# A change to a kernel

A Trainium2 kernel in Tile. Each change is traced through the code before it is run; then its result is given, and at the end why.

## The inputs

From the reference program:

~~~python
D_MODEL = 1024
BATCH = 1
SEQ = 512
DEPTH = 1
HEAD_DIM = 64
NSA_HEADS = 8
NSA_KV = 2
SWA_HEADS = 8
SWA_KV = 1
CMP_STRIDE = 16
CMP_LEN = 2 * CMP_STRIDE
CMP_HIDDEN = 256
SEL_LEN = 64
SEL_TOPN = 16
SEL_LOCAL = 2
NSA_WINDOW = 512
SWA_WINDOW = 128
Q_BLOCK = 128
D_FF = 2816
ROPE_THETA = 10000.0
RMS_EPS = 1e-6
FFN_HALF = 0.5
NEG_INF = -1e30
FORCE = 1e9
NSA_Q_W = NSA_HEADS * HEAD_DIM
NSA_KV_W = NSA_KV * HEAD_DIM
NSA_GATE_W = 3 * NSA_HEADS
SWA_Q_W = SWA_HEADS * HEAD_DIM
SWA_KV_W = SWA_KV * HEAD_DIM
IN_WIDTHS = (NSA_Q_W, NSA_KV_W, NSA_KV_W, NSA_KV_W, NSA_KV_W, NSA_KV_W, NSA_KV_W, NSA_GATE_W,
             SWA_Q_W, SWA_KV_W, SWA_KV_W, D_MODEL, D_MODEL)
kernel_name = 'hybrid_nsa_swa_sink_macaron'
_drawn_inputs = setup_inputs
def setup_inputs(seed: int = 0) -> dict:
    key = jax.random.key(seed)
    ks = jax.random.split(key, 24)
    f32 = jnp.float32
    def w(k, shape, fan_in):
        return jax.random.normal(k, shape, f32) * fan_in ** -0.5
    def gain(k, shape):
        return 1.0 + 0.02 * jax.random.normal(k, shape, f32)
    w_in_width = sum(IN_WIDTHS)
    return {
        'x': jax.random.normal(ks[0], (BATCH, SEQ, D_MODEL), f32),
        'positions': jnp.broadcast_to(jnp.arange(SEQ, dtype=jnp.int32), (BATCH, SEQ)),
        'norm_ffn1': gain(ks[1], (DEPTH, D_MODEL)),
        'ffn1_gate': w(ks[2], (DEPTH, D_MODEL, D_FF), D_MODEL),
        'ffn1_up': w(ks[3], (DEPTH, D_MODEL, D_FF), D_MODEL),
        'ffn1_down': w(ks[4], (DEPTH, D_FF, D_MODEL), D_FF),
        'norm_mix': gain(ks[5], (DEPTH, D_MODEL)),
        'w_in': w(ks[6], (DEPTH, D_MODEL, w_in_width), D_MODEL),
        'cmp_pe_k': 0.1 * jax.random.normal(ks[7], (DEPTH, CMP_LEN, HEAD_DIM), f32),
        'cmp_k_w1': w(ks[8], (DEPTH, CMP_LEN * HEAD_DIM, CMP_HIDDEN), CMP_LEN * HEAD_DIM),
        'cmp_k_w2': w(ks[9], (DEPTH, CMP_HIDDEN, HEAD_DIM), CMP_HIDDEN),
        'cmp_pe_v': 0.1 * jax.random.normal(ks[10], (DEPTH, CMP_LEN, HEAD_DIM), f32),
        'cmp_v_w1': w(ks[11], (DEPTH, CMP_LEN * HEAD_DIM, CMP_HIDDEN), CMP_LEN * HEAD_DIM),
        'cmp_v_w2': w(ks[12], (DEPTH, CMP_HIDDEN, HEAD_DIM), CMP_HIDDEN),
        'swa_sinks': jax.random.normal(ks[13], (DEPTH, SWA_HEADS), f32),
        'w_branch_a': w(ks[14], (DEPTH, NSA_Q_W, D_MODEL), NSA_Q_W),
        'w_branch_b': w(ks[15], (DEPTH, SWA_Q_W, D_MODEL), SWA_Q_W),
        'w_out': w(ks[16], (DEPTH, D_MODEL, D_MODEL), D_MODEL),
        'norm_ffn2': gain(ks[17], (DEPTH, D_MODEL)),
        'ffn2_gate': w(ks[18], (DEPTH, D_MODEL, D_FF), D_MODEL),
        'ffn2_up': w(ks[19], (DEPTH, D_MODEL, D_FF), D_MODEL),
        'ffn2_down': w(ks[20], (DEPTH, D_FF, D_MODEL), D_FF),
        'norm_final': gain(ks[21], (D_MODEL,)),
    }
def setup_inputs(seed=0):
    import zlib
    import numpy as np
    out = dict(_drawn_inputs(seed))
    spreads = {}
    factors = {'norm_ffn1': 6.123,
     'norm_mix': 8.0,
     'cmp_pe_k': 8.0,
     'cmp_pe_v': 21.508,
     'swa_sinks': 64.0,
     'norm_ffn2': 7.318,
     'norm_final': 7.504}
    for name, (base, spread) in spreads.items():
        noise = np.random.default_rng([zlib.crc32(name.encode()), seed]).standard_normal(out[name].shape)
        drawn = base * np.exp(spread * noise) if base else spread * noise
        out[name] = jnp.asarray(drawn.astype(out[name].dtype))
    for name, factor in factors.items():
        out[name] = (out[name] * factor).astype(out[name].dtype)
    return out
~~~

## The kernel

This version passes the check below. Parts that the changes do not touch are left out, as marked.

~~~python
import math
from contextlib import ExitStack
import concourse.bass as bass
import concourse.tile as tile
from concourse import mybir
from concourse._compat import with_exitstack
F32 = mybir.dt.float32
F32R = mybir.dt.float32r
I32 = mybir.dt.int32
AF = mybir.ActivationFunctionType
OP = mybir.AluOpType
AX = mybir.AxisListType
S = 512
D = 1024
KD = D // 128
# ... lines 16 to 31 left out
FOUR_ORDER = 1, 5, 6, 3, 7, 2, 4
LAST_ROWS = 0, 1, 4, 5, 2, 3
LAST_ORDER = 0, 1, 4, 5, 2, 3
# ... lines 35 to 41 left out
    for _ in range(3):
# ... lines 43 to 50 left out
def f32(ap):
    return ap.bitcast(F32)
class Weights:
# ... lines 54 to 58 left out
        self.raw_pool = ctx.enter_context(tc.tile_pool(name="wraw", bufs=self.RAW))
        pool = ctx.enter_context(tc.tile_pool(name="wring", bufs=1))
        self.hi = pool.tile([128, self.SLOTS, 8, 128], F32R, name="whi")
        self.lo = pool.tile([128, self.SLOTS, 8, 128], F32R, name="wlo")
# ... lines 63 to 65 left out
        self.raw = []
# ... lines 67 to 79 left out
        raw, out = {}, {}
# ... lines 81 to 112 left out
            t = (self.raw_pool if n_raw < self.RAW else self.more).tile([128, 8, 128], F32, name="raw")
# ... lines 114 to 116 left out
    def place(self, i):
        s = i % self.SLOTS
        return self.apart[i] if i in self.apart else (self.hi[:, s], self.lo[:, s])
# ... lines 120 to 122 left out
        hi, lo = (w[:, k0:k1] for w in self.place(i))
        engine.tensor_tensor(lo, self.raw[i][:, k0:k1], f32(hi), op=OP.subtract)
    def split(self, i, k0, k1):
        self.high(i, k0, k1)
        self.low(i, k0, k1, self.nc.vector)
    def prep(self, n):
        while self.prepped <= n and self.prepped < len(self.blocks):
            i = self.prepped
            self.load(i + self.RAW + self.more_bufs - 1)
            self.split(i, 0, self.blocks[i][1])
            self.prepped += 1
# ... lines 134 to 143 left out
    def next(self):
        i = self.pos
        self.prep(i + self.AHEAD)
        self.pos += 1
        return self.place(i)
# ... lines 149 to 155 left out
def flat(t):
    return t.rearrange("p a b -> p (a b)")
# ... lines 158 to 209 left out
        self.at, self.count, self.where = [0.0] * n, 0, {}
# ... lines 211 to 215 left out
        self.at[i] = NEVER
    def give(self, key, at):
        self.at[self.where.pop(key)] = at
class Task:
    def __init__(self, us, emit, take, give, rank):
        self.us, self.emit, self.take, self.give, self.rank = us, emit, take, give, rank
        self.left, self.next, self.after, self.ready, self.sources = 0, [], [], 0.0, []
class Schedule:
# ... lines 224 to 229 left out
    def add(self, us, emit, after=(), take=(), give=(), rank=0):
# ... lines 231 to 256 left out
    def run(self):
        ready = [t for t in self.tasks if t.left == 0]
        for _ in self.tasks:
# ... lines 260 to 269 left out
            _, t, e, end = best
# ... lines 271 to 287 left out
def layer(ctx, tc, a, out):
# ... lines 289 to 294 left out
    psum = ctx.enter_context(tc.tile_pool(name="psum", bufs=2, space=bass.MemoryType.PSUM))
    W = Weights(tc, ctx)
    ctx.enter_context(tc.manual_schedule())
    turn = [0]
    def acc(filler=True):
        turn[0] += 1
        return psum.tile([128, 512], F32, name="acc" if filler else ("acc", "o", "s")[turn[0] % 3])
    def tbank(dtype=F32):
        return psum.tile([128, 4, 128], dtype, name="tp")
    def pool(name, bufs=1, side="left"):
        return tc.tile_pool(name=name, bufs=bufs, side=side, reuse_waits="tile")
    def mm(out, lhsT, rhs, start, stop):
        tensor.matmul(out, lhsT, rhs, start=start, stop=stop)
    def split(hi, lo, src):
        scalar.copy(hi, src)
        vector.tensor_tensor(lo, src, f32(hi), op=OP.subtract)
# ... lines 311 to 349 left out
    def half(n, what, kh, f, nf):
# ... lines 351 to 376 left out
    def plan_ffn(n, begun=0, rows=()):
        lo, hi = UNITS.get(n, (0, 0))
        for (f0, f1), tiles in zip(THIRDS, TILES if n == 2 else THIRDS):
# ... lines 380 to 400 left out
            for d in range(KD):
                W.plan(cols(a[f"ffn{n}_down"], D, f0 * 128, f1 - f0, d * 128, 128), f1 - f0)
    def plan_in(c0, n, early=False):
        for c in range(c0, c0 + n, 128):
            W.plan(cols(a["w_in"], WIN, 0, KD, c, 128), KD, early)
# ... lines 406 to 425 left out
    for d in range(KD):
# ... lines 427 to 430 left out
    for d in range(KD):
        W.plan(cols(a["w_out"], D, 0, KD, d * 128, 128), KD)
    plan_ffn(2, rows=[THIRDS[2][0] + j for j in LAST_ROWS])
    uh = main.tile([128, KD, S], F32R, name="uh")
    ul = main.tile([128, KD, S], F32R, name="ul")
    G = main.tile([128, 16, S], F32R, name="G")
    sqacc = main.tile([128, S], F32, name="sqacc")
    r_b = main.tile([128, S], F32, name="r_b")
# ... lines 439 to 444 left out
    gpsimd.affine_select(ident, ones, pattern=[[-1, 128]], compare_op=OP.is_equal, fill=0.0, base=0,
# ... lines 446 to 460 left out
    def build_masks():
        gpsimd.memset(mask_n, 0.0)
        gpsimd.affine_select(mask_n, mask_n, pattern=[[-1, 512]], compare_op=OP.is_ge, fill=BIG, base=384,
                             channel_multiplier=1)
        gpsimd.memset(mask_s, 0.0)
        gpsimd.affine_select(mask_s, mask_s, pattern=[[-1, 256]], compare_op=OP.is_ge, fill=BIG, base=128,
                             channel_multiplier=1)
        gpsimd.affine_select(mask_s, mask_s, pattern=[[1, 256]], compare_op=OP.is_gt, fill=BIG, base=0,
                             channel_multiplier=-1)
        gpsimd.memset(mask_c, 0.0)
        gpsimd.affine_select(mask_c, mask_c, pattern=[[128, 4], [-16, 32]], compare_op=OP.is_ge, fill=BIG,
                             base=-31, channel_multiplier=1)
        gpsimd.affine_select(seen, ones[:, :1], pattern=[[0, 1]], compare_op=OP.is_ge, fill=0.0, base=-31,
# ... lines 474 to 483 left out
    def rope_tables(p, inv, pc):
# ... lines 485 to 492 left out
        def times_rounded(dst, src, by):
            vector.tensor_scalar(dst, src, by, MAGIC, op0=OP.mult, op1=OP.add)
            vector.tensor_scalar(dst, dst, MAGIC, None, op0=OP.subtract)
        def less(dst, f, part, src):
            vector.scalar_tensor_tensor(dst, f, -part, src, op0=OP.mult, op1=OP.add)
        yield
# ... lines 499 to 502 left out
        yield
        for part in TWO_PI_PARTS:
            less(ang, k, part, ang)
        yield
        for part, c in zip(TWO_PI_PARTS, WRAP_PARTS):
# ... lines 508 to 510 left out
            yield
# ... lines 512 to 514 left out
        yield
# ... lines 516 to 523 left out
    def norm_in(d, norm):
        g = gains[:, norm, d:d + 1]
        scalar.activation(uh[:, d], h[:, d], AF.Identity, scale=g)
        vector.scalar_tensor_tensor(ul[:, d], h[:, d], g, f32(uh[:, d]), op0=OP.mult, op1=OP.subtract)
        square(d)
    square_tag = ["z"]
    def square(d):
        if d == 0:
            scalar.activation(sqacc, h[:, d], AF.Square)
        else:
            sq = temp.tile([128, S], F32, name=square_tag[0])
            scalar.activation(sq, h[:, d], AF.Square)
            gpsimd.tensor_tensor(sqacc, sqacc, sq, op=OP.add)
    def norm_col():
        ps = tbank()
        for t in range(4):
            mm(ps[:, 0, t:t + 1], sqacc[:, t * 128:(t + 1) * 128], ones[:, :1], True, True)
        return col_of(ps[:, 0, :4])
    def col_of(sums):
        v = temp.tile([128, 4], F32, name="nv", bufs=1)
        vector.tensor_scalar(v, sums, 1.0 / D, EPS, op0=OP.mult, op1=OP.add)
        y = temp.tile([128, 4], F32, name="ny", bufs=1)
        gpsimd.tensor_tensor(y, v, mhalf, op=OP.pow)
        b = temp.tile([128, 4], F32, name="nb", bufs=1)
# ... lines 548 to 550 left out
        col = temp.tile([128, 4], F32, name="rcol", bufs=1)
        vector.tensor_tensor(col, y, b, op=OP.mult)
        return col
    def norm_rows(col):
        dg = sqacc.rearrange("p (t c) -> p t c", t=4)
        for t in range(4):
            vector.tensor_scalar(dg[:, t], ident, col[:, t:t + 1], None, op0=OP.mult)
        ps = tbank()
        for t in range(4):
            mm(ps[:, t], ones, dg[:, t], True, True)
        scalar.copy(r_b, flat(ps))
# ... lines 562 to 568 stand in the diff
            mm(ps, wl[:, k], xh(k), False, k == n - 1)
    u_in = (lambda k: uh[:, k]), (lambda k: ul[:, k])
    g_in = (lambda k: G[:, k]), (lambda k: G[:, 8 + k])
    def swiglu(pg, pu, j):
        z = temp.tile([128, S], F32, name="z")
        vector.tensor_tensor(z, pg, r_b, op=OP.mult)
        s = temp.tile([128, S], F32, name="s")
        scalar.activation(s, z, AF.Silu)
        t = temp.tile([128, S], F32, name="t")
        vector.tensor_tensor(t, pu, r_b, op=OP.mult)
        g = temp.tile([128, S], F32, name="g")
        vector.tensor_tensor(g, s, t, op=OP.mult)
        split(G[:, j], G[:, 8 + j], g)
    both = {}
    def sums_of_u(n, k):
        g1, g2 = gains[:, n, k:k + 1], gains[:, n, 4 + k:5 + k]
        (h11, h12), (h21, h22) = ((h[:, d, :256], h[:, d, 256:]) for d in (k, 4 + k))
        b, p, q = (temp.tile([128, 2, 256], F32, name=name) for name in "zst")
        scalar.activation(b[:, 0], h12, AF.Identity, scale=g1)
        scalar.activation(b[:, 1], h22, AF.Identity, scale=g2)
        vector.scalar_tensor_tensor(p[:, 0], h11, g1, b[:, 0], op0=OP.mult, op1=OP.subtract)
        vector.tensor_tensor(p[:, 1], b[:, 1], p[:, 0], op=OP.add)
        vector.tensor_tensor(q[:, 0], b[:, 0], b[:, 1], op=OP.subtract)
        vector.scalar_tensor_tensor(q[:, 1], h21, g2, p[:, 1], op0=OP.mult, op1=OP.subtract)
        for i, x in ((0, p), (2, q)):
            split(both["hi"][:, k, i:i + 2], both["lo"][:, k, i:i + 2], x)
# ... lines 595 to 600 left out
    later, owed = [], []
    def settle(todo):
        for x in todo:
            x()
        todo.clear()
    def unit(j):
        banks = {n: psum.tile([128, 2, 256], F32, name=n) for n in ("acc", "o", "s")}
        home = {1: "acc", 2: "acc", 5: "s", 3: "s", 6: "o", 7: "o", 4: "o"}
        r0, r1 = (r_b[:, None, c:c + 256].to_broadcast([128, 2, 256]) for c in (0, 256))
        p = sqacc.rearrange("p (a c) -> p a c", a=2)
        u, w, z, t = (temp.tile([128, 2, 256], F32, name=name) for name in "stzg")
        tt = vector.tensor_tensor
        def gated(s, x, i):
            tt(x, s, x, op=OP.mult)
            hi, lo = (G[:, b:b + 2, i * 256:i * 256 + 256] for b in (j, 8 + j))
            later.append(lambda: scalar.copy(hi, x))
            owed.append(lambda: tt(lo, x, f32(hi), op=OP.subtract))
        def silu(x):
            later.append(lambda: scalar.activation(x, x, AF.Silu))
        for m in PRODUCTS:
            wh, wl = W.next()
            settle(later)
            xh, xl = right(m)
            ps = banks[home[m]]
            new = m in (1, 5, 6)
            for k in range(4):
                for i in range(2):
                    o, n = ps[:, i], 2 * k + i
                    for step, (a_, x) in enumerate(((wh, xh), (wh, xl), (wl, xh))):
                        tensor.matmul(o, a_[:, n], x(k), start=new and n == step == 0, stop=n == 7 and step == 2,
                                      skip_group_check=True)
            if m == 1:
                settle(owed)
# ... lines 634 to 636 left out
            if m == 5:
                tt(w, p, ps, op=OP.subtract)
# ... lines 639 to 644 left out
            if m == 3:
                tt(u, ps, u, op=OP.subtract)
# ... lines 647 to 653 left out
    def ffn(after, begun, side, sums, early):
        norm = {}
        def col():
            norm["col"] = col_of(sums)
        def rows():
            norm_rows(norm["col"])
            for j, b in enumerate(begun):
                swiglu(*b, j)
        lo, hi = UNITS[1]
        adds = unit_sums(1)
        for third, (f0, f1) in enumerate(THIRDS):
            f = f0 + (len(begun) if f0 == 0 else 0)
            while f < f1:
                if lo <= f < hi:
# ... lines 668 to 671 left out
                    if f > lo + 2:
                        next(early, None)
                    continue
                first = f == len(begun)
                pg = acc(False)
                mm3(pg, W.next(), u_in, KD, col if first else None)
                pu = acc(False)
                mm3(pu, W.next(), u_in, KD, rows if first else None)
                swiglu(pg, pu, f - f0)
                f += 1
                if third == 0:
                    if f == 8:
                        sums_of_u(0, 0)
                    next(side, None)
                    for _ in range(6):
                        next(adds, None)
                else:
                    next(early, None)
                    next(side, None)
            settle(later)
            settle(owed)
            for d in range(KD):
                po = acc(False)
                mm3(po, W.next(), g_in, f1 - f0)
                if third == 2 and d < KD - 1:
                    W.prep(W.pos + W.AHEAD)
                vector.scalar_tensor_tensor(h[:, d], po, 0.5, h[:, d], op0=OP.mult, op1=OP.add)
                if third == 0:
                    if d < 3:
                        sums_of_u(0, d + 1)
                    next(side, None)
                if third == 1 and d in (0, 2, 4, 6, 7):
                    next(early, None)
                if third == 2:
                    after(d)
        for g in (adds, side, early):
            for _ in g:
                pass
    hd = tc.dram_tile([KD, 128, S], F32, name="hd")
    with pool("h1") as h_pool, pool("temp1", 2) as temp, pool("tables") as tables, ExitStack() as starting:
        start = starting.enter_context(pool("start"))
        h = h_pool.tile([128, KD, S], F32, name="h")
        x = start.tile([128, 4, D], F32, name="x")
        rows = tables.tile([128, 128], F32, name="rows")
        posi = tables.tile([128, 128], I32, name="posi")
        w_in0 = start.tile([128, KD, 2, 256], F32, name="w_in0")
        nc.scalar.dma_start(rows[0:8], dram(a["norm_ffn1"], 0, [[128, 8], [1, 128]]))
        nc.scalar.dma_start(w_in0[:, 0:1, 0], cols(a["ffn1_gate"], DFF, 0, 1, 0, 256))
        scalar.copy(mhalf[:, 3:4], mhalf[:, 2:3])
        for d0, d1 in ((0, 1), (1, 2), (2, 4), (4, 6), (6, 8)):
            nc.sync.dma_start(x[:, :, d0 * 128:d1 * 128],
                              dram(a["x"], d0 * 128, [[D, 128], [128 * D, 4], [1, (d1 - d0) * 128]]))
            for i, n in enumerate(("ffn1_gate", "ffn1_up")):
# ... lines 725 to 727 left out
        def load_rest():
            for i, n in enumerate(("norm_mix", "norm_ffn2", "norm_final")):
                nc.sync.dma_start(rows[8 * i + 8:8 * i + 16], dram(a[n], 0, [[128, 8], [1, 128]]))
# ... lines 731 to 765 left out
        def begin(pairs, k, parts=range(3)):
# ... lines 767 to 785 left out
        for pairs, d in ((PAIRS[:2], 6), (PAIRS[:2], 7), (PAIRS[2:], 6), (PAIRS[2:], 7)):
# ... lines 787 to 806 left out
            both["hi"], both["lo"] = (sums_pool.tile([128, 4, 4, 256], F32R, name=n) for n in ("bhi", "blo"))
# ... lines 808 to 814 left out
    with ExitStack() as mixing:
        temp = mixing.enter_context(pool("temp2", 2))
# ... lines 817 to 842 left out
        def heads(ps, n=64):
# ... lines 844 to 852 left out
        hi, lo = W.next_pair()
        kcv_ps = [psum.tile([128, 512], F32, name=n)[:, None, :256] for n in "ooss"]
        for k in range(KD):
            for t in range(4):
                o, ts = kcv_ps[t][:, 0], slice(t * 128, t * 128 + 128)
# ... lines 858 to 860 left out
            if k == 3:
                col = norm_col()
# ... lines 863 to 879 left out
        def task(engines, emit, after=(), **kw):
# ... lines 881 to 910 left out
        def take_blocks(n):
            first = pos[0]
# ... lines 913 to 921 left out
        class Bank:
            def get(self, name, dtype=F32, shape=(128, 512)):
                if not hasattr(self, "ps"):
                    self.ps = psum.tile(list(shape), dtype, name=name)
                return self.ps
        def project(done):
            first, hi, lo = take_blocks(2)
            for t0 in (0, 2):
                b = Bank()
                for t in range(2):
                    ts = slice((t0 + t) * 128, (t0 + t) * 128 + 128)
# ... lines 933 to 955 left out
        def rope_tasks(src, t0, nt, nh, key, x, give=()):
# ... lines 957 to 961 left out
            x2 = task(either(us), lambda e: engine[e].tensor_tensor(r.o, r.o, r.b, op=OP.add), (x,), rank=-1)
# ... lines 963 to 1009 left out
        def q_done(slot0, wait=()):
            def done(t0, ps, b, x):
                key = slot0, t0
                r, _, x2 = rope_tasks(lambda: heads(ps()), t0, 2, 4, key, x, [(r_acc, b)])
# ... lines 1014 to 1018 left out
                lo = task(either(0.6), lambda e: engine[e].tensor_tensor(s.ql[..., 64:128], r.o, f32(s.ql[..., 0:64]),
# ... lines 1020 to 1063 left out
        def compress_in(ix):
            out = []
            for g in range(2):
# ... lines 1067 to 1075 left out
                def add(bank=bank, s=s):
# ... lines 1077 to 1079 left out
                    for par in range(2):
                        rows = slice(par * 64, par * 64 + 64)
# ... lines 1082 to 1093 left out
        def compress(ix, r, ins):
            b = Bank()
            first, hi, lo = take_blocks(2)
# ... lines 1097 to 1113 left out
            def sums():
                ps = bank.get("tp", F32, (128, 4, 128))
                for c in range(2):
                    mm(ps[:, c, 0:64], hid[:, c * 128:c * 128 + 128], s2, True, True)
# ... lines 1118 to 1168 left out
        def gate_early(d):
            first, hi, lo = take_blocks(1)
# ... lines 1171 to 1302 left out
        def attend(units):
            s_last = t_last = v_last = None
            for n, u in enumerate(units):
                ring = {2: r_pc, 3: r_pw}.get(u.ty, r_p)
                per = 4 if u.n <= 128 else 2 if u.n <= 256 else 1
                rank = n
                cs = []
                for h0 in range(0, 4, per):
                    hs = list(range(h0, h0 + per))
                    b = Bank()
                    first = h0 == 0
                    def s_emit(u=u, hs=hs, b=b, first=first):
                        if first:
# ... lines 1316 to 1319 left out
                    if first and u.ty < 2:
                        u.order = nsa_count[0]
                        nsa_count[0] += 1
                        after += {0: swa_turns, 1: p_free, 2: kcv_turns}.get(u.order, [])
                    s_last = task(("pe", pe_us), s_emit, after, rank=rank,
                                  take=[(r_s, b)] + ([(ring, u)] if first else []))
# ... lines 1326 to 1336 left out
                    cs.append(x)
                w = 32 if u.ty == 2 else 128
                for kb in range(u.nb):
                    b = Bank()
                    p = Turned()
                    def t_emit(u=u, kb=kb, b=b, w=w):
                        ps = b.get("tp", F32, (128, 4, 128))
                        for hd in range(4):
                            tensor.transpose(ps[:w, hd], u.p[:, hd, kb * w:kb * w + w], ident)
                    t_last = task(("pe", 0.45), t_emit, (t_last, *cs), rank=rank, take=[(r_tp, b)],
                                  give=[(ring, u)] if kb == u.nb - 1 else ())
                    if u.ty == 3 and kb == u.nb - 1:
                        swa_turns.append(t_last)
                    def high(b=b, p=p, w=w):
# ... lines 1351 to 1354 left out
                        scalar.copy(p.hi, flat(b.ps)[:w])
                    def low(b=b, p=p, w=w):
                        vector.tensor_tensor(p.lo, flat(b.ps)[:w], f32(p.hi), op=OP.subtract)
                    hi = task(("act", 0.59), high, (t_last,), rank=rank, take=[(r_pt, p)])
                    lo = task(("dve", 0.69), low, (hi,), rank=rank, give=[(r_tp, b)])
                    def value(u=u, kb=kb, p=p):
                        o = u.o.get("o")
                        if u.ty == 2:
                            mm(o, u.v(kb), p.both, False, True)
                            return
                        mm(o, u.v(kb), p.hi, kb == 0 and u.first, False)
                        mm(o, u.v(kb), p.lo, False, kb == u.nb - 1 and u.last)
                    v_last = task(("pe", 0.23 if u.ty == 2 else 0.455), value, (v_last, lo, *u.v_ready), rank=rank,
                                  give=[(r_pt, p)],
                                  take=[(r_o, u.o)] if kb == 0 and u.first else ())
                if not u.last:
                    continue
                t = Turned()
                def up(u=u, t=t):
                    t.up = att.tile([64, 2, 2, 128], F32, name="up")
                    scalar.copy(t.up.rearrange("p a b c -> p (a b c)"), u.o.ps[64:128])
# ... lines 1376 to 1382 left out
                x = task(("act", 0.41), lambda u=u, t=t: scalar.copy(G[:, u.slot, 0:256], flat(t.o)), (x,), rank=rank)
                task(either(0.37), lambda e, u=u, t=t: engine[e].tensor_tensor(
                    G[:, u.slot, 256:512], flat(t.o), f32(G[:, u.slot, 0:256]), op=OP.subtract), (x,), rank=rank,
# ... lines 1386 to 1390 left out
        W.pos = pos[0]
        W.prepped = pos[0] + 2
# ... lines 1393 to 1398 left out
        h = h_pool.tile([128, KD, S], F32, name="h")
# ... lines 1400 to 1403 left out
        with pool("merge", 2, side="right") as mp:
            mh, ml = (mp.tile([128, KD, S], F32R, name=n, bufs=1) for n in ("mh", "ml"))
            def load_z(d):
                z = mp.tile([128, S], F32, name="z%d" % (d // KD))
# ... lines 1408 to 1411 left out
            for d in range(KD):
                nc.sync.dma_start(h[:, d], hd[d])
                gates_z = [za, zb]
                if d + 1 < KD:
                    za = load_z(d + 1)
                if d not in GB_EARLY:
                    gates_z[1] = mp.tile([128, S], F32, name="z1")
                    ps = acc(False)
                    mm3(ps, W.next(), u_in, KD)
                    vector.tensor_tensor(gates_z[1], ps, r_b, op=OP.mult)
                if d + 1 in GB_EARLY:
                    zb = load_z(KD + d + 1)
                for z, x in zip(gates_z[::-1], (b_in, a_in)):
                    scalar.activation(z, z, AF.Sigmoid)
                    ps = acc(False)
                    mm3(ps.rearrange("p (t c) -> p t c", t=4), W.next(), x, 4)
# ... lines 1428 to 1430 left out
                split(mh[:, d], ml[:, d], y)
            m_in = (lambda k: mh[:, k]), (lambda k: ml[:, k])
            for d in range(KD):
                ps = acc(False)
                mm3(ps, W.next(), m_in, KD)
                vector.tensor_tensor(h[:, d], ps, h[:, d], op=OP.add)
                norm_in(d, 2)
    with pool("temp3", 2) as temp, pool("end") as end:
        o_t = end.tile([128, 4, D], F32, name="o_t")
        base = len(W.blocks) - 6
        left_hi = G.rearrange("p a b -> p (a b)")[:, :7168].rearrange("p (n m c) -> p n m c", n=4, m=7)
        left = {}
        def make_room():
            h_stack.close()
            left["lo"] = h_stack.enter_context(pool("left", side="right")).tile([128, 4, 7, 256], F32R, name="left")
        def make_room_again():
# ... lines 1447 to 1449 left out
            for j in range(2):
                W.apart[base + j] = apart[:, 0, j], apart[:, 1, j]
            left["g_b"] = tail.tile([128, D], F32, name="g_b")
        LEFT = {1: 0, 2: 1, 4: 2, 5: 3, 6: 4, 7: 5, 3: 6}
        def rows_of(j):
            return (G[:, 14], G[:, 15]) if j == 0 else (G[:, j], G[:, 8 + j])
        def gated(pg, pu, j, pairs):
            z = temp.tile([128, S], F32, name="z")
            vector.tensor_tensor(z, pg, r_b, op=OP.mult)
            s = temp.tile([128, S], F32, name="s")
            scalar.activation(s, z, AF.Silu)
# ... lines 1461 to 1469 stand in the diff
            g, p = left["g"], j // 2
            o = g[:, 1:3] if j % 2 else g[:, 0:8:7]
            vector.tensor_tensor(o, *(x.rearrange("p (i c) -> p i c", i=2) for x in (s, t)), op=OP.mult)
            if j % 2 == 0:
                return
            if j == 7:
                W.prep(W.pos + 3)
            operands(g, p)
        def operands(g, p):
            hi, lo = left_hi[:, p], left["lo"][:, p]
            vector.tensor_tensor(g[:, 3], g[:, 7], g[:, 2], op=OP.subtract)
            scalar.copy(hi[:, 0:4], g[:, 0:4])
            vector.tensor_tensor(g[:, 4], g[:, 3], g[:, 0], op=OP.subtract)
            vector.tensor_tensor(lo[:, 0:4], g[:, 0:4], f32(hi[:, 0:4]), op=OP.subtract)
            vector.tensor_tensor(g[:, 5], g[:, 0], g[:, 7], op=OP.subtract)
            vector.scalar_tensor_tensor(g[:, 6], g[:, 1], -1.0, g[:, 4], op0=OP.mult, op1=OP.subtract)
            scalar.copy(hi[:, 4:7], g[:, 4:7])
            vector.tensor_tensor(lo[:, 4:7], g[:, 4:7], f32(hi[:, 4:7]), op=OP.subtract)
        tokens = {}
        def sums_of_tokens(f):
            k, second = f // 2, f % 2
            tt, stt = vector.tensor_tensor, vector.scalar_tensor_tensor
            if not second:
                x, y = tokens["a"] = [temp.tile([128, S], F32, name="y") for _ in range(2)]
                for o, d in ((x, k), (y, 4 + k)):
                    tt(o, f32(uh[:, d]), f32(ul[:, d]), op=OP.add)
                p = tokens["p"] = temp.tile([128, 2, 256], F32, name="t")
                tt(p[:, 0], y[:, 256:], x[:, 256:], op=OP.subtract)
                tt(p[:, 1], x[:, :256], x[:, 256:], op=OP.subtract)
            else:
                (x, y), s1 = tokens["a"], tokens["p"][:, 0]
                p = temp.tile([128, 2, 256], F32, name="s")
                stt(p[:, 0], s1, -1.0, x[:, :256], op0=OP.mult, op1=OP.subtract)
                stt(p[:, 1], y[:, :256], -1.0, p[:, 0], op0=OP.mult, op1=OP.subtract)
            split(four_hi[:, k, 2 * second:2 * second + 2], four_lo[:, k, 2 * second:2 * second + 2], p)
# ... lines 1505 to 1511 stand in the diff
            def operand(m, k):
                if m in slot:
                    return four_hi[:, k, slot[m]], four_lo[:, k, slot[m]]
                d, c = {1: (0, 0), 2: (4, 0), 4: (4, 256)}[m]
                return uh[:, d + k, c:c + 256], ul[:, d + k, c:c + 256]
            def gated(o, s, i):
                later.append(lambda: vector.scalar_tensor_tensor(o, o, minus[:, i:i + 1], s, op0=OP.mult, op1=OP.mult))
            for m in FOUR_ORDER:
                new = m in (1, 5, 6)
                if new:
                    banks[home[m]] = [psum.tile([128, S], F32, name=home[m]) for _ in range(2)]
                for kk in range(2):
                    wh, wl = (x.rearrange("p (a b) c -> p a (b c)", a=2) for x in W.next())
                    settle(later)
                    for t in range(2):
                        c, ps = slice(t * 128, t * 128 + 128), banks[home[m]][t]
                        for k in range(2):
                            ah, al = (x[:, c] for x in operand(m, 2 * kk + k))
# ... lines 1530 to 1537 stand in the diff
                    nc.sync.dma_start(left["g_b"], dram(a["norm_final"], 0, [[0, 128], [1, D]]))
                if m in made:
                    x, n = made[m]
                    x += [temp.tile([128, S], F32, name=n) for _ in range(2)]
                for t in range(2):
                    ps = banks[home[m]][t]
                    if m == 1:
                        scalar.copy(p[t], ps)
                    if m == 5:
                        vector.tensor_tensor(w[t], ps, p[t], op=OP.add)
                    if m == 6:
# ... lines 1549 to 1551 left out
                    if m == 7:
                        vector.tensor_tensor(w[t], ps, w[t], op=OP.add)
                    if m == 2:
                        scalar.activation(z[t], ps, AF.Silu, scale=col[:, t:t + 1])
                        gated(u[t], z[t], t)
                    if m == 4:
                        vector.tensor_tensor(p[t], ps, p[t], op=OP.add)
                        scalar.activation(p[t], p[t], AF.Silu, scale=col[:, 2 + t:3 + t])
                        gated(w[t], p[t], 2 + t)
            def turned(parts):
                ps = tbank()
# ... lines 1563 to 1598 stand in the diff
        turns, steps = [], in_ffn2()
        def turn_back():
            if turns:
                turns.pop(0)()
        def down():
            home = {1: "acc", 6: "acc", 7: "acc", 5: "o", 3: "o", 2: "s", 4: "s"}
            gets = {1: ((0, 0, 0.5),), 5: ((0, 1, 0.5), (1, 1, 0.5)), 2: ((0, 0, 0.5),), 6: (), 3: ((0, 1, -0.5),),
                    4: ((1, 0, 0.5),), 7: ()}
            more = {6: ((0, 1, OP.subtract),), 7: ((1, 0, OP.add), (1, 1, OP.subtract))}
            banks = {}
            u = [temp.tile([128, 512], F32, name="y") for _ in range(2)]
            for n, (m, g) in enumerate(STEPS):
                if n == 0:
                    turn_back()
                if n % 3 == 2:
                    next(steps, None)
                if g == 0:
                    banks[m] = [psum.tile([128, 512], F32, name=home[m]) for _ in range(2)]
                wh, wl = (w.rearrange("p (a b) c -> p a (b c)", a=2) for w in W.next())
                for t in range(2):
                    ps, c = banks[m][t], slice(t * 128, t * 128 + 128)
                    for q in range(2):
                        ah, al = (x[:, 2 * g + q, LEFT[m], c] for x in (left_hi, left["lo"]))
                        mm(ps, ah, wh[:, q], g == q == 0, False)
                        mm(ps, al, wh[:, q], False, False)
                        mm(ps, ah, wl[:, q], False, g == q == 1)
# ... lines 1625 to 1628 left out
                    if m in more:
                        vector.scalar_tensor_tensor(u[t], ps, 0.5, u[t], op0=OP.mult, op1=OP.add)
                    for i, k, by in gets[m]:
                        y = o_t[:, 2 * i + t, k * 512:k * 512 + 512]
                        vector.scalar_tensor_tensor(y, ps, by, y, op0=OP.mult, op1=OP.add)
                    for i, k, op in more.get(m, ()):
                        y = o_t[:, 2 * i + t, k * 512:k * 512 + 512]
                        vector.tensor_tensor(y, y, u[t], op=op)
            turn[0] = 0
        def residual(d):
            ps = tbank()
# ... lines 1640 to 1649 stand in the diff
            W.split(base + 3, 0, 8)
            for t in range(4):
                ts = slice(t * 128, t * 128 + 128)
                sums = temp.tile([128, 3], F32, name="sums")
                groups = (0, 512, 1024) if t < 3 else (0, 512, 768, 1024)
# ... lines 1655 to 1668 stand in the diff
                    scalar.activation(sq[:, :c1 - c0], y, AF.Square, accum_out=sums[:, half:half + 1])
                    if half < last:
                        so_far = temp.tile([128, 1], F32, name="first%d" % half)
                        vector.tensor_scalar(so_far, sums[:, half:half + 1], 1.0 / D, first if half else EPS,
                                             op0=OP.mult, op1=OP.add)
                        first = so_far
                        gpsimd.tensor_tensor(y, y, left["g_b"][:, cs], op=OP.mult)
                m, p, b, col = (temp.tile([128, 1], F32, name=n) for n in ("fv", "fy", "fb", "fcol"))
                vector.tensor_scalar(m, sums[:, last:last + 1], 1.0 / D, first, op0=OP.mult, op1=OP.add)
                gpsimd.tensor_tensor(p, m, mhalf[:, 0:1], op=OP.pow)
                vector.scalar_tensor_tensor(b, p, m, p, op0=OP.mult, op1=OP.mult)
                vector.tensor_scalar(b, b, -0.5, 1.5, op0=OP.mult, op1=OP.add)
                vector.tensor_tensor(col, p, b, op=OP.mult)
                o = dram(out, t * 128 * D, [[D, 128], [1, D]])
                scalar.activation(o_t[:, t, 0:512], o_t[:, t, 0:512], AF.Identity, scale=col)
                nc.scalar.dma_start(o[:, 0:512], o_t[:, t, 0:512])
                c0 = groups[last]
                vector.scalar_tensor_tensor(o_t[:, t, c0:D], o_t[:, t, c0:D], col, left["g_b"][:, c0:D], op0=OP.mult,
                                            op1=OP.mult)
                if c0 > 512:
                    nc.sync.dma_start(o[:, c0:D], o_t[:, t, c0:D])
                    vector.tensor_scalar(o_t[:, t, 512:c0], o_t[:, t, 512:c0], col, None, op0=OP.mult)
                    nc.sync.dma_start(o[:, 512:c0], o_t[:, t, 512:c0])
                else:
                    nc.sync.dma_start(o[:, 512:D], o_t[:, t, 512:D])
        last = finish()
        norm = {}
        def col():
            norm["col"] = norm_col()
        def rows():
            norm_rows(norm["col"])
            norm["minus"] = minus = temp.tile([128, 4], F32, name="minus", bufs=1)
            vector.tensor_scalar(minus, norm["col"], -1.0, None, op0=OP.mult)
        def back(n):
            for _ in range(n):
                turn_back()
        for third, (f0, f1) in enumerate(TILES):
            if third == 2:
                make_room_again()
            for f in range(f0, f1):
                if any(x <= f < x + 4 for x in FOURS):
                    if f in FOURS:
                        four(f - THIRDS[third][0], third < 2)
# ... lines 1712 to 1734 stand in the diff
                    gated(pg, pu, f - THIRDS[2][0], False)
                else:
                    gated(pg, pu, f, True)
                    sums_of_tokens(f)
                if f:
                    next(steps, None)
            if third < 2:
                down()
        for _ in last:
            pass
_INS = ["x", "positions", "norm_ffn1", "ffn1_gate", "ffn1_up", "ffn1_down", "norm_mix", "w_in", "cmp_pe_k",
        "cmp_k_w1", "cmp_k_w2", "cmp_pe_v", "cmp_v_w1", "cmp_v_w2", "swa_sinks", "w_branch_a", "w_branch_b",
        "w_out", "norm_ffn2", "ffn2_gate", "ffn2_up", "ffn2_down", "norm_final"]
_OUT = (1, S, D)
# ... lines 1749 to 1764 left out
~~~

## The check

Each version is built for the chip and then run in the instruction-level simulator with its race detector on. The run must end, and the outputs must be finite and agree with the reference within bounds. A version can fail by a data race, a semaphore race, a deadlock, NaN or inf, wrong values, a read of memory that it has not written, or a refusal by the build. The simulator fills memory that was never written with NaN and refuses most reads of bytes that still belong to an earlier tile. Tile gives a tile its slot at its first write; tiles of one tag take their slots in the order in which the code first writes them, while other ready work may be reordered; a deadlock over slots is found when the kernel is built.

## Change 1, to the kernel above

~~~diff
--- before.py
+++ after.py
@@ -562,7 +562,9 @@
     def mm3(ps, w, x, n, amid=None):
         (wh, wl), (xh, xl) = w, x
         for k in range(n):
-            if amid is not None and k == n * 3 // 4:
+            if isinstance(amid, dict):
+                amid.get(k, int)()
+            elif amid is not None and k == n * 3 // 4:
                 amid()
             mm(ps, wh[:, k], xh(k), k == 0, False)
             mm(ps, wh[:, k], xl(k), False, False)
@@ -1461,9 +1463,8 @@
             t = temp.tile([128, S], F32, name="t")
             vector.tensor_tensor(t, pu, r_b, op=OP.mult)
             if not pairs:
-                g = temp.tile([128, 8, 256], F32, name="g", bufs=1).rearrange("p m c -> p (m c)")[:, :S]
-                vector.tensor_tensor(g, s, t, op=OP.mult)
-                split(*rows_of(j), g)
+                vector.tensor_tensor(s, s, t, op=OP.mult)
+                split(*rows_of(j), s)
                 return
             if j % 2 == 0:
                 left["g"] = temp.tile([128, 8, 256], F32, name="g", bufs=1)
@@ -1505,7 +1506,7 @@
         def four(j, pairs):
             home = {1: "acc", 2: "acc", 5: "s", 3: "s", 6: "o", 7: "o", 4: "o"}
             slot = {5: 0, 7: 1, 6: 2, 3: 3}
-            p, u, w, z = [], [], [], []
+            p, u, w, z, back_rows = [], [], [], [], []
             made = {1: (p, "z"), 5: (w, "t"), 6: (u, "s"), 2: (z, "y")}
             col, minus = norm["col"], norm["minus"]
             banks = {}
@@ -1530,8 +1531,10 @@
                             for step, (x, y) in enumerate(((ah, wh), (al, wh), (ah, wl))):
                                 tensor.matmul(ps, x, y[:, k], start=new and kk == k == step == 0,
                                               stop=kk == k == 1 and step == 2, skip_group_check=True)
-                    if m == 1 and kk == 1 or m == 5:
+                    if m in FOUR_ORDER[:3]:
                         turn_back()
+                    if m == 4 and kk == 1 and not pairs:
+                        W.prep(base + 1)
                 if m == 3:
                     next(steps, None)
                 if m == 3 and not pairs:
@@ -1563,36 +1566,40 @@
                 for i, (x, n) in enumerate(parts):
                     tensor.transpose(ps[:, i], x[:, n * 128:n * 128 + 128], ident)
                 return ps
-            def pair_rows(x, first):
+            def rows_back(x, to):
                 banks = [turned([(x[t], 2 * q + n) for n in range(2) for t in range(2)]) for q in range(2)]
                 for q, ps in enumerate(banks):
-                    scalar.copy(x[q], flat(ps))
-                if first:
-                    for q, ps in enumerate(banks):
-                        hi, lo = (y[:, j // 2 + q, 0:2] for y in (left_hi, left["lo"]))
-                        scalar.copy(flat(hi), x[q])
-                        vector.tensor_tensor(flat(lo), x[q], f32(flat(hi)), op=OP.subtract)
-            def operands_of(q):
-                hi, lo = left_hi[:, j // 2 + q], left["lo"][:, j // 2 + q]
+                    scalar.copy(to[q], flat(ps))
+            def operands_in(q, a, b, x):
+                hi, lo = (flat(y[:, j // 2 + q, a:b]) for y in (left_hi, left["lo"]))
+                scalar.copy(hi, x)
+                vector.tensor_tensor(lo, x, f32(hi), op=OP.subtract)
+            def first_rows():
+                rows_back(u, u)
+                for q in range(2):
+                    operands_in(q, 0, 2, u[q])
+            def second_rows():
+                back_rows.extend(temp.tile([128, S], F32, name="y") for _ in range(2))
+                rows_back(w, back_rows)
+                back_rows.append(temp.tile([128, 8, 256], F32, name="g", bufs=1))
+            def sums(q):
                 a11, a12 = u[q][:, :256], u[q][:, 256:]
-                a21, a22 = w[q][:, :256], w[q][:, 256:]
-                g = temp.tile([128, 8, 256], F32, name="g", bufs=1)
-                vector.tensor_tensor(g[:, 3], a21, a22, op=OP.subtract)
-                vector.tensor_tensor(g[:, 5], a11, a21, op=OP.subtract)
-                vector.tensor_tensor(g[:, 4], g[:, 3], a11, op=OP.subtract)
-                vector.scalar_tensor_tensor(g[:, 6], a12, -1.0, g[:, 4], op0=OP.mult, op1=OP.subtract)
-                scalar.copy(hi[:, 2], a22)
-                scalar.copy(hi[:, 3:7], g[:, 3:7])
-                vector.tensor_tensor(lo[:, 2], a22, f32(hi[:, 2]), op=OP.subtract)
-                vector.tensor_tensor(lo[:, 3:7], g[:, 3:7], f32(hi[:, 3:7]), op=OP.subtract)
+                a21, a22 = back_rows[q][:, :256], back_rows[q][:, 256:]
+                g = back_rows[2][:, 4 * q:4 * q + 4]
+                vector.tensor_tensor(g[:, 0], a21, a22, op=OP.subtract)
+                vector.tensor_tensor(g[:, 2], a11, a21, op=OP.subtract)
+                vector.tensor_tensor(g[:, 1], g[:, 0], a11, op=OP.subtract)
+                vector.scalar_tensor_tensor(g[:, 3], a12, -1.0, g[:, 1], op0=OP.mult, op1=OP.subtract)
+                operands_in(q, 2, 3, a22)
+            def parts_of_sums(q):
+                operands_in(q, 3, 7, flat(back_rows[2][:, 4 * q:4 * q + 4]))
             def whole(n):
                 ps = turned([(x, n) for x in (*u, *w)])
                 split(*rows_of(j + n), flat(ps))
             if pairs:
-                pair_rows(u, True)
-                turns.append(lambda: pair_rows(w, False))
+                turns.extend((first_rows, second_rows))
                 for q in range(2):
-                    turns.append(lambda q=q: operands_of(q))
+                    turns.extend((lambda q=q: sums(q), lambda q=q: parts_of_sums(q)))
             else:
                 for n in range(4):
                     turns.append(lambda n=n: whole(n))
@@ -1640,10 +1647,18 @@
             for t in range(4):
                 tensor.transpose(ps[:, t], h[:, d, t * 128:(t + 1) * 128], ident)
             scalar.copy(o_t[:, :, d * 128:(d + 1) * 128], ps)
+        def products(ps, ts, cs, terms):
+            for n in terms:
+                b = LAST_ORDER[n]
+                j = LAST_ROWS[b]
+                wh, wl = (w.rearrange("p k c -> p (k c)")[:, cs] for w in W.place(base + b))
+                gh, gl = (x[:, ts] for x in rows_of(j))
+                mm(ps, gh, wh, n == 0, False)
+                mm(ps, gl, wh, False, False)
+                mm(ps, gh, wl, False, n == 5)
+        groups_ps = []
         def finish():
-            W.prep(base + 1)
             W.load(base + 5)
-            yield
             for j in (4, 5, 2):
                 W.split(base + j, 0, 8)
             yield
@@ -1655,14 +1670,12 @@
                 last = len(groups) - 2
                 for half, (c0, c1) in enumerate(zip(groups, groups[1:])):
                     cs = slice(c0, c1)
-                    ps = acc(False)[:, :c1 - c0]
-                    for n, b in enumerate(LAST_ORDER):
-                        j = LAST_ROWS[b]
-                        wh, wl = (w.rearrange("p k c -> p (k c)")[:, cs] for w in W.place(base + b))
-                        gh, gl = (x[:, ts] for x in rows_of(j))
-                        mm(ps, gh, wh, n == 0, False)
-                        mm(ps, gl, wh, False, False)
-                        mm(ps, gh, wl, False, n == 5)
+                    ps = groups_ps.pop(0) if groups_ps else acc(False)[:, :c1 - c0]
+                    if t == half == 0:
+                        groups_ps.append(acc(False)[:, :512])
+                        products(ps, ts, slice(0, 512), range(5))
+                        products(groups_ps[0], ts, slice(512, 1024), range(5))
+                    products(ps, ts, cs, (5,) if t == 0 else range(6))
                     y = o_t[:, t, cs]
                     vector.scalar_tensor_tensor(y, ps, 0.5, y, op0=OP.mult, op1=OP.add)
                     sq = temp.tile([128, 512], F32, name="z")
@@ -1712,23 +1725,20 @@
                         next(steps, None)
                         turn[0] = 2
                     continue
-                if third == 2:
-                    settle(later)
-                    next(last)
                 pg = acc(False)
                 wp = W.next()
                 settle(later)
-                mm3(pg, wp, u_in, KD, col if f == 0 else None)
-                back(third)
+                mm3(pg, wp, u_in, KD, col if f == 0 else {2: turn_back, 6: turn_back} if third == 1 else None)
+                if third == 2:
+                    back(2)
+                    next(last)
                 pu = acc(False)
-                mm3(pu, W.next(), u_in, KD, rows if f == 0 else (lambda: back(third)) if third else None)
+                mm3(pu, W.next(), u_in, KD, rows if f == 0 else {2: turn_back, 6: lambda: back(3 - third)} if third else None)
                 if f < 2:
                     for d in range(4 * f, 4 * f + 4):
                         residual(d)
                 if f == 1:
                     make_room()
-                if third == 2:
-                    next(last)
                 if third < 2 and f + 1 == f1:
                     W.prep(W.pos + 2)
                 if third:
~~~

### Trace

1. The diff, in order.
 - `mm3`: `amid` may be a dict from k to a callable.
 - `gated`, unpaired: the product goes in place into the tag "s" tile; the "g" tile is dropped.
 - `four`: new list `back_rows`; `turn_back()` after both kk of m = 1, 5, 6; `W.prep(base + 1)` at m = 4, kk = 1 in the unpaired call.
 - Row turns: `pair_rows` and `operands_of` become `first_rows`, `second_rows`, `sums`, `parts_of_sums`. They use tags "y" and "g", PSUM tag "tp", `left_hi` and `left["lo"]`.
 - `finish`: one yield fewer. Its t = 0 groups are opened together in two banks.
 - Tile loop: turns at k = 2 and 6; `next(last)` moves between `pg` and `pu`.

2. `amid.get(k, int)()` calls `int()` harmlessly at other k. KD is 8, so keys 2 and 6 both occur. Tile f = 0 still passes the callables `col` and `rows`, which take the `elif` at k = 6. The other tiles of third 0 pass None.

3. How many tiles surround each `four`? TILES and FOURS are left out, but the old `finish` had two yields and the old loop called `next(last)` twice per ordinary tile of third 2. That fits one ordinary tile there, after a `four`. In third 1 an ordinary tile uses `rows_of(f - THIRDS[2][0])`. Row 0 is `G[:, 14]` and `G[:, 15]`, outside the first 7168 columns that `left_hi` covers (14 × 512). The old three turns equal 1 + 1 in that tile plus 1 in `down`. So third 1 reads as two `four` calls and one ordinary tile.

4. Are all six new turns consumed before `down`? The first `four` leaves six. The second pops two each at m = 1, 5, 6, then leaves six more. The ordinary tile pops at pg k = 2 and 6, at pu k = 2, and `back(3 - 1)` = 2 at pu k = 6: five. `down` pops the sixth at n == 0, before its first matmul. The last writer of the operands, `parts_of_sums(1)`, therefore precedes every read in `STEPS`. In third 2 the four `whole` turns go as `back(2)`, one, and `back(1)`, before `gated`.

5. Can tag slots deadlock (two each for "s", "t", "y", one for "g")? Second `four`:
 - at m = 1 kk 1, `second_rows` makes the last reads of old w ("t"); new w tiles come at m = 5;
 - at m = 6 kk 0, `sums(1)` makes the last reads of old u ("s") and of `back_rows` ("y"); new u is made after the kk loop, and new z ("y") at m = 2;
 - "g" ends with `parts_of_sums(1)` at m = 6 kk 1; the next "g" is written only by the ordinary tile's `sums(0)`.
 Every older reader is issued before the new first write.

6. The ordinary tile of third 1: `second_rows` takes two "y" tiles. z of the preceding `four` had its last read in a `gated` lambda queued at m = 2 and settled in m = 4's loop. `gated` then wants "s" and "t"; u was last read by `sums(1)` at pu k = 6, already issued. `down` lists its "y" tiles before its turn, but Tile gives the slot at first write, which cannot fall before the matmuls of that step; `back_rows` is finished then. The in-place `tensor_tensor(s, s, t)` also removes a "g" request that would have met the held `back_rows[2]`.

7. Are u and w final when turned? The m = 2 lambdas are settled in m = 4, and the m = 4 lambdas by `settle(later)` before the next `mm3`, or in the next `four`'s m = 1 kk 0, whose `turn_back` follows it. `rows_back(u, u)` forms both "tp" banks before either copy overwrites u.

8. Operand shapes: `operands_in(q, 0, 2, u[q])` flattens [128, 2, 256] to 512 columns; (2, 3) gives 256 for `a22`; (3, 7) gives 1024, matching four rows of `back_rows[2]`. Old g indices 3, 5, 4, 6 map to 0, 2, 1, 3 with the same arithmetic: g[1] = g[0] − a11 and g[3] = −a12 − g[1]. Writes go to SBUF on ScalarE and VectorE; "tp" is read by `scalar.copy`. No GpSimd instruction touches PSUM, which the Trainium skill's PSUM page forbids.

9. Weights: does moving the splits of base + 4, + 5, + 2 before pu's `W.next()` overwrite block base − 1? Slots are `i % self.SLOTS`; SLOTS is left out. The collisions would be at ring sizes 5, 6 and 3. The printed layout suggests four: `place` holds base and base + 1 apart, so six final blocks leave four for the ring, and `base + 3` alone is split after the yield, where it would replace base − 1. With four slots, base + 2 replaces base − 2, which pg has just read; base + 4 and base + 5 fall on slots of blocks already multiplied. The size remains unseen, but the printed lines support this reading.

10. `W.prep(base + 1)` at m = 4 kk 1 comes after that step's matmuls. Blocks base and base + 1 go into `apart`, assigned in `make_room_again()` at the start of third 2. Raw tiles: `W.load(base + 5)` leaves base + 2 to base + 5 unsplit, as many as before. The body of `load` is left out.

11. `finish`, t = 0: `acc(False)` twice gives two differently named PSUM tiles, hence two banks. Terms 0 to 4 open each with start at n == 0; term 5 closes the first. In half 1 `groups_ps.pop(0)` returns the second, and only term 5 is added, with stop. The PSUM page's rule against two open groups that both use start in one bank and quadrant is not met. Each tile t ≥ 1 runs range(6). Base + 3 is split before this, and all six G rows are issued earlier. `next(last)` is called once and one yield remains, so the tail runs under `for _ in last`.

12. Weighing: no ordering, tag or shape fault was found. The riskiest access is the early split into the weight ring, closed as far as shown by the deferred `W.split(base + 3, 0, 8)` and the apart blocks. Next is "s" and "y" reuse, closed by `sums(1)` being popped at m = 6 or by `back(3 - third)`. The forecast is a pass, with the unseen ring size as the remaining doubt.

Verdict before the run: it passes the check (chance of passing: 83 in 100).

### Result

The version passed the check. It also gave the right result on a Trainium2 chip.

## Why change 1 passed

A near version deadlocked:

~~~text
DeadlockException: Deadlock detected!
Tile g_8952 (needed by I-8953, InstTensorTensor from kernel.py::1467) is waiting for a slot of tag 'g' (without tag= or offset=, a tile's tag is its name) of pool 'temp3' (bufs=1); all of that tag's slots are held by g_8898.
Tile raw_8999 (needed by I-9000, InstDMACopy from kernel.py::115) is waiting for a slot of tag 'raw' (without tag= or offset=, a tile's tag is its name) of pool 'wraw' (bufs=4); all of that tag's slots are held by raw_8844, raw_8906, raw_8942, raw_8981.
If the tiles on a line above must be live at the same time, raise bufs= for their tag or give some of them another tag.
  line 1772, in kernel: with tile.TileContext(nc) as tc:
~~~

From that version to this one:

~~~diff
--- before.py
+++ after.py
@@ -1464,7 +1464,6 @@
             vector.tensor_tensor(t, pu, r_b, op=OP.mult)
             if not pairs:
-                g = temp.tile([128, 8, 256], F32, name="g", bufs=1).rearrange("p m c -> p (m c)")[:, :S]
-                vector.tensor_tensor(g, s, t, op=OP.mult)
-                split(*rows_of(j), g)
+                vector.tensor_tensor(s, s, t, op=OP.mult)
+                split(*rows_of(j), s)
                 return
             if j % 2 == 0:
@@ -1735,5 +1734,5 @@
                     next(last)
                 pu = acc(False)
-                mm3(pu, W.next(), u_in, KD, rows if f == 0 else {2: turn_back, 6: turn_back} if third else None)
+                mm3(pu, W.next(), u_in, KD, rows if f == 0 else {2: turn_back, 6: lambda: back(3 - third)} if third else None)
                 if f < 2:
                     for d in range(4 * f, 4 * f + 4):
~~~

The easiest place to break is the "g" tag of `temp`, declared `bufs=1`. `second_rows` puts one "g" tile in `back_rows`. `sums(0)` first writes it and `parts_of_sums(1)` last reads it.

In the ordinary tile before `down`, five of the six queued turns run: two in `pg`, then `turn_back` and `back(3 - third)` in `pu`. `down` issues the sixth, `parts_of_sums(1)`. "g" is thus still held when `gated` runs. The passing line `vector.tensor_tensor(s, s, t, op=OP.mult)` asks for no "g".

The near version asked for one there and issued only four turns first. Its message has `g_8952` waiting on `g_8898`. By the hunk header, line 1467 of that version is `vector.tensor_tensor(g, s, t, op=OP.mult)` in `gated`, and the "g" tile that the code still holds there is `back_rows[2]`. The freeing reads came later in program order, behind the blocked `InstTensorTensor`. The `raw` line is likely a consequence, since raw blocks are freed by splits.

Changing the turn count alone would still leave `parts_of_sums(1)` after `gated` (not run). The count matters for another reason: with four turns plus one in `down`, the last operands would be written after `down` read them (not run).

The rule comes from the message and the code: a slot is freed only after its last access, so under `tc.manual_schedule()` that access must not be issued behind an instruction waiting for the slot.

The trace in hindsight. The forecast was right. Steps 4 and 6 decided it: five turns before `gated`, the sixth in `down`, and a "g" request that "would have met the held `back_rows[2]`". The near version's message confirms that clash. Step 12 ranked the weight ring above tag reuse, and the near run shows only the tag reuse.

Step 3 inferred the tile order from left-out `TILES` and `FOURS`. Step 6 relied on an unseen first write of "y" in `down`. Step 9 guessed `SLOTS`, and step 10 relied on an unseen `load`. The pass shows that these places hold in this version, without showing the ring size. The separate chip result was also right.

To carry over. Under `tc.manual_schedule()`, when queued work keeps a single-buffer tile across calls, count the turns issued before each new request for that tag, and check that the old tile's last read is not issued after the instruction that waits for the slot.
